# A change to a kernel

A Trainium2 kernel in Tile. Each change is traced through the code before it is run; then its result is given, and at the end why.

## The inputs

From the reference program:

~~~python
D_MODEL = 1024
BATCH = 1
SEQ = 1024
DEPTH = 1
DEC_BATCH = 8
DEC_SEQ = 8
PAST_LEN = 1024
PAGE_SIZE = 128
N_META = 16
ATTN_HEADS = 4
HEAD_DIM = 64
V_DIM = 2 * HEAD_DIM
ATTN_WIDTH = ATTN_HEADS * V_DIM
CONV_WIDTH = D_MODEL - ATTN_WIDTH
QK_COLS = ATTN_HEADS * 2 * HEAD_DIM
IN_COLS = 2 * QK_COLS + ATTN_WIDTH + 3 * CONV_WIDTH
CONV_K = 3
D_FF = 2816
Q_BLOCK = 128
RMS_EPS = 1e-6
SUBLN_EPS = 1e-5
NEG_INF = -1e30
kernel_name = "hymba_diffattn_shortconv_macaron_step"
_drawn_inputs = setup_inputs
def setup_inputs(seed: int = 0) -> dict:
    key = jax.random.key(seed)
    ks = jax.random.split(key, 32)
    n_pages = PAST_LEN // PAGE_SIZE
    n_used = DEC_BATCH * n_pages
    n_pool = n_used + n_used // 4
    f32 = jnp.float32
    def nrm(k, shape, scale):
        return jax.random.normal(k, shape, f32) * scale
    def gain(k):
        return 1.0 + nrm(k, (DEPTH, D_MODEL), 0.05)
    page_table = jax.random.permutation(ks[0], n_pool)[:n_used].reshape(DEC_BATCH, n_pages).astype(jnp.int32)
    return {
        "x_prompt": nrm(ks[1], (BATCH, SEQ, D_MODEL), 1.0),
        "x_sample": nrm(ks[2], (DEC_BATCH, DEC_SEQ, D_MODEL), 1.0),
        "cache_k": nrm(ks[3], (DEPTH, n_pool, PAGE_SIZE, ATTN_HEADS, 2, HEAD_DIM), 1.0),
        "cache_v": nrm(ks[4], (DEPTH, n_pool, PAGE_SIZE, ATTN_HEADS, V_DIM), 1.0),
        "state_conv": nrm(ks[5], (DEPTH, DEC_BATCH, CONV_K - 1, CONV_WIDTH), 1.0),
        "page_table": page_table,
        "meta_tokens": nrm(ks[6], (N_META, D_MODEL), 1.0),
        "ffn1_pre_g": gain(ks[7]),
        "ffn1_w_gate": nrm(ks[8], (DEPTH, D_MODEL, D_FF), D_MODEL ** -0.5),
        "ffn1_w_up": nrm(ks[9], (DEPTH, D_MODEL, D_FF), D_MODEL ** -0.5),
        "ffn1_w_down": nrm(ks[10], (DEPTH, D_FF, D_MODEL), D_FF ** -0.5),
        "ffn1_post_g": gain(ks[11]),
        "mix_pre_g": gain(ks[12]),
        "w_in": nrm(ks[13], (DEPTH, D_MODEL, IN_COLS), D_MODEL ** -0.5),
        "lambda_q1": nrm(ks[14], (DEPTH, HEAD_DIM), 0.1),
        "lambda_k1": nrm(ks[15], (DEPTH, HEAD_DIM), 0.1),
        "lambda_q2": nrm(ks[16], (DEPTH, HEAD_DIM), 0.1),
        "lambda_k2": nrm(ks[17], (DEPTH, HEAD_DIM), 0.1),
        "subln_g": 1.0 + nrm(ks[18], (DEPTH, V_DIM), 0.05),
        "conv_w": nrm(ks[19], (DEPTH, CONV_K, CONV_WIDTH), CONV_K ** -0.5),
        "w_out": nrm(ks[20], (DEPTH, D_MODEL, D_MODEL), D_MODEL ** -0.5),
        "mix_post_g": gain(ks[21]),
        "ffn2_pre_g": gain(ks[22]),
        "ffn2_w_gate": nrm(ks[23], (DEPTH, D_MODEL, D_FF), D_MODEL ** -0.5),
        "ffn2_w_up": nrm(ks[24], (DEPTH, D_MODEL, D_FF), D_MODEL ** -0.5),
        "ffn2_w_down": nrm(ks[25], (DEPTH, D_FF, D_MODEL), D_FF ** -0.5),
        "ffn2_post_g": gain(ks[26]),
    }
def setup_inputs(seed=0):
    import zlib
    import numpy as np
    out = dict(_drawn_inputs(seed))
    spreads = {}
    factors = {'lambda_q1': 8.0, 'subln_g': 2.692, 'ffn2_post_g': 3.556}
    for name, (base, spread) in spreads.items():
        noise = np.random.default_rng([zlib.crc32(name.encode()), seed]).standard_normal(out[name].shape)
        drawn = base * np.exp(spread * noise) if base else spread * noise
        out[name] = __import__('jax').numpy.asarray(drawn.astype(out[name].dtype))
    for name, factor in factors.items():
        out[name] = (out[name] * factor).astype(out[name].dtype)
    return out
~~~

## The kernel

This version passes the check below. Parts that the changes do not touch are left out, as marked.

~~~python
import math
from contextlib import ExitStack
import concourse.bass as bass
import concourse.tile as tile
from concourse import mybir
from concourse._compat import with_exitstack
F32 = mybir.dt.float32
F32R = mybir.dt.float32r
I32 = mybir.dt.int32
AF = mybir.ActivationFunctionType
ALU = mybir.AluOpType
AX = mybir.AxisListType
P = 128
D = 1024
C = D // P
N_META, SEQ = 16, 1024
TP = N_META + SEQ
DB, DT = 8, 8
TS = DB * DT
T = TP + TS
TG = [(0, 384), (384, 768), (768, 1104)]
H, DH, DV = 4, 64, 128
# ... lines 23 to 25 left out
PAGE, NPG = 128, 8
LAMBDA_INIT = 0.8 - 0.6 * math.exp(-0.0)
RMS_EPS, SUBLN_EPS = 1e-6, 1e-5
BW = 1104
# ... lines 30 to 32 left out
def hybrid_step(ctx: ExitStack, tc: tile.TileContext, ins, outs, n_pool, stop=None):
    nc = tc.nc
    pool = lambda name, bufs, space=None: ctx.enter_context(
        tc.tile_pool(name=name, bufs=bufs, **({"space": space} if space else {})))
    const = pool("const", 1)
    tmp = pool("tmp", 3)
# ... lines 39 to 53 stand in the diff
        uid[0] += 1
        return f"{s}_{uid[0]}"
# ... lines 56 to 65 stand in the diff
    onesD = cst[:, K_OND:K_OND + P]
    onesV = cst[:, K_ONV:K_ONV + P]
    gains = const.tile([P, 6, C], F32, name="gains")
    sync.dma_start(gains, ins["gains"])
    misc = const.tile([P, 13], F32, name="misc")
    sync.dma_start(misc, ins["misc"])
    lamv = tmp.tile([P, 4, DH], F32, tag="q", name="lamv", bufs=1)
    sync.dma_start(lamv, ins["lams"].to_broadcast([P, 4, DH]))
    pt = const.tile([1, DB * NPG], I32, name="pt")
    sync.dma_start(pt, ins["page_table"])
    G_F1PRE, G_F1POST, G_MPRE, G_MPOST, G_F2PRE, G_F2POST = range(6)
    for g in (G_F1POST, G_F2POST):
        nc.vector.tensor_scalar(gains[:, g, :], gains[:, g, :], 0.5, None, op0=ALU.mult)
    one = const.tile([1, 1], F32, name="one")
    nc.vector.memset(one, 1.0)
    sub_g = const.tile([P, 1], F32, name="sub_g")
    nc.vector.tensor_scalar(sub_g, misc[:, 12:13], 1.0 - LAMBDA_INIT, None, op0=ALU.mult)
    eps_r = const.tile([P, 1], F32, name="eps_r")
    nc.vector.memset(eps_r, RMS_EPS)
    eps_s = const.tile([P, 1], F32, name="eps_s")
    nc.vector.memset(eps_s, SUBLN_EPS)
    lt = tmp.tile([P, 2, DH], F32, tag="r", name="lt", bufs=2)
    nc.vector.tensor_tensor(lt, lamv[:, 0::2, :], lamv[:, 1::2, :], op=ALU.mult)
    ls = const.tile([P, 2], F32, name="ls")
    nc.vector.tensor_reduce(ls, lt, op=ALU.add, axis=AX.X)
    nc.scalar.activation(ls, ls, AF.Exp)
    lr = const.tile([P, 2], F32, name="lr")
    nc.vector.memset(lr[:, 0:1], 1.0)
    nc.vector.scalar_tensor_tensor(lr[:, 1:2], ls[:, 1:2], -LAMBDA_INIT, ls[:, 0:1],
                                   op0=ALU.add, op1=ALU.subtract)
    sgn = const.tile([P, 1], F32, name="sgn")
    nc.vector.scalar_tensor_tensor(sgn, cst[:, K_SGN + 1:K_SGN + 2], lr[:, 1:2],
                                   cst[:, K_SGN:K_SGN + 1], op0=ALU.mult, op1=ALU.add)
    x_spill = [dram.tile([P, C, b - a], F32, name=f"x_spill{i}") for i, (a, b) in enumerate(TG)]
    x_mid = [dram.tile([P, C, b - a], F32, name=f"x_mid{i}") for i, (a, b) in enumerate(TG)]
# ... lines 101 to 107 stand in the diff
        low_on.tensor_tensor(lo, raw, hi.bitcast(F32), op=ALU.subtract)
        return hi, lo
    def three(ps, lh, ll, rh, rl, first, last):
        nc.tensor.matmul(ps, lh, rh, start=first, stop=False)
        nc.tensor.matmul(ps, lh, rl, start=False, stop=False)
        nc.tensor.matmul(ps, ll, rh, start=False, stop=last)
# ... lines 114 to 120 stand in the diff
        nc.scalar.activation(q, ss_ps, AF.Ln, bias=eps_t)
# ... lines 122 to 129 stand in the diff
            nc.scalar.activation(ss, src, AF.Square)
        else:
            s = temp("sq", n)
            nc.scalar.activation(s, src, AF.Square)
            on.tensor_tensor(ss, ss, s, op=ALU.add)
    def mean_r(r, ss, n):
        ps = bank("st")[:, :n]
        nc.tensor.matmul(ps, onesD, ss, start=True, stop=True)
        return rsqrt(r, ps, n, eps_r, RMS_EPS)
    def norm_r(i, ss):
        n = TG[i][1] - TG[i][0]
        return mean_r(const.tile([P, n], F32, tag=f"R{i}", name=nm("R"), bufs=1), ss, n)
    def act_tiles(i):
        n = TG[i][1] - TG[i][0]
        return (act.tile([P, C, n], F32R, tag=f"ah{i}", name=nm("ah")),
                act.tile([P, C, n], F32R, tag=f"al{i}", name=nm("al")))
    def y_tile(i):
        return yp.tile([P, C, TG[i][1] - TG[i][0]], F32, tag=f"y{i}", name=nm("y"))
    def split_gain(ah, al, x, c, g):
        gc = gains[:, g, c:c + 1]
        nc.scalar.activation(ah[:, c, :], x, AF.Copy, scale=gc)
        nc.vector.scalar_tensor_tensor(al[:, c, :], x, gc, ah[:, c, :].bitcast(F32), op0=ALU.mult, op1=ALU.subtract)
    def junction(i, y, ss, res, g_post, g_pre, dst):
        n = TG[i][1] - TG[i][0]
        xs = []
        for c in range(C):
            xr = temp("xr", n)
            sync.dma_start(xr, res[:, c, :])
            xs.append(xr)
        r = mean_r(temp("r", n), ss, n)
        if g_pre is not None:
            ss2 = temp("ss", n)
            ah, al = act_tiles(i)
# ... lines 163 to 169 stand in the diff
            elif c % 2:
                sync.dma_start(dst[:, c - 1:c + 1, :], y[:, c - 1:c + 1, :])
        if g_pre is None:
            yield None
        else:
            sync.dma_start(dst, y)
            yield ah, al
            yield norm_r(i, ss2)
    class Inputs:
        def __init__(self):
            self.of = [None] * 3
        def __getitem__(self, i):
            return self.of[i]
        def halves(self, i, gen):
# ... lines 184 to 208 stand in the diff
            last = b == len(BLOCKS) - 1
# ... lines 210 to 233 stand in the diff
                t0, t1 = TG[i]
                ps = bank("dn")[:, :t1 - t0]
                s = slice(d * P, (d + 1) * P)
                for f in fs:
                    three(ps, wd[f][0][:, s], wd[f][1][:, s], hid[f][0][:, t0:t1], hid[f][1][:, t0:t1],
                          f == fs[0], f == fs[-1])
                if b == 0:
                    nc.scalar.activation(ys[i][:, d, :], ps, AF.Copy)
                else:
                    nc.vector.tensor_tensor(ys[i][:, d, :], ys[i][:, d, :], ps, op=ALU.add)
# ... lines 244 to 258 stand in the diff
                    for i in range(3):
                        down(i, d)
                        down(i, d + 1)
# ... lines 262 to 275 stand in the diff
                for d in range(C):
                    down(i, d)
                    sq_add(ss, ys[i][:, d, :], d == 0, n, nc.vector)
                gens.append(junction(i, ys[i], ss, res[i], g_post, g_pre, dst[i]))
            for i in range(3):
                if fetch:
                    part(first, second, nxt, gens, i)
                else:
                    first(i)
                    second(i)
                    next(gens[i])
        return nxt, gens, pre
    fetch_ffn = lambda w: lambda: [split_unit(w[0, x], nc.gpsimd) for x in range(2)]
    pre = fetch_ffn(ins["w1_gu"])()
    def enter(i):
        n = TG[i][1] - TG[i][0]
        x = y_tile(i)
        ah, al = act_tiles(i)
        ss = temp("ss", n)
        for c in range(C):
            sync.dma_start(x[:, c, :], ins[f"x{i}"][:, c, :])
            split_gain(ah, al, x[:, c, :], c, G_F1PRE)
            sq_add(ss, x[:, c, :], c == 0, n, nc.gpsimd)
        yield ah, al
        yield norm_r(i, ss)
    a, gens = Inputs(), [enter(i) for i in range(3)]
# ... lines 302 to 328 stand in the diff
            for m in range(2):
                r = slice(m * DH, (m + 1) * DH)
                nc.vector.tensor_copy(qs[r, u, :, m * 8:m * 8 + 8], x[r, TP:T].rearrange("p (b q) -> p b q", b=DB))
        else:
            nc.vector.tensor_copy(ks[:, u - 4, :], x[:, T - 80:T])
            sync.dma_start(outs["k_t"][u - 4], x[:, :T])
    def load_qk(h, new):
        q1, kh, kl = [], [], []
        for m in range(2):
            raws = []
            for u in (h, 4 + h):
                raw = raw_tile(TP)
                for half in range(2):
                    sync.dma_start(raw[half * DH:(half + 1) * DH, :], qk_spill[u, m * DH:(m + 1) * DH, :])
                raws.append(raw)
            q = new()
            nc.scalar.activation(q, raws[0], AF.Copy)
            nc.gpsimd.tensor_tensor(q[DH:P, :], raws[0][DH:P, :], q[DH:P, :].bitcast(F32), op=ALU.subtract)
            k_, l_ = new(), new()
            nc.scalar.activation(k_, raws[1], AF.Copy)
            nc.gpsimd.tensor_tensor(l_, raws[1], k_.bitcast(F32), op=ALU.subtract)
            q1.append(q)
            kh.append(k_)
            kl.append(l_)
        return q1, (kh, kl)
    vt = [yp.tile([P, n, 512], F32R, tag=f"y{i}", name=f"vt{i}") for i, n in enumerate((6, 6, 5))]
    v_low8 = const.tile([P, 512], F32R, name="v_low8")
    v_new = const.tile([P, 512], F32, name="v_new")
    def v_of(j, low):
        x = 2 * j + low
        return v_low8 if x == 17 else vt[x // 6][:, x % 6, :]
    def v_proj():
        units = [split_unit(w_in[8 + u], nc.gpsimd) for u in range(4)]
        for j in range(9):
            t0, t1 = j * P, min((j + 1) * P, T)
            i = t0 // 384
            n = t1 - t0
            o = t0 - TG[i][0]
            ps = bank("mm")[:n]
            for c in range(C):
                wh, wl = units[c // 2]
                s = slice((c % 2) * 512, (c % 2) * 512 + 512)
                xh, xl = a[i][0][:, c, o:o + n], a[i][1][:, c, o:o + n]
                nc.tensor.matmul(ps, xh, wh[:, s], start=(c == 0), stop=False)
                nc.tensor.matmul(ps, xh, wl[:, s], start=False, stop=False)
                nc.tensor.matmul(ps, xl, wh[:, s], start=False, stop=(c == C - 1))
            v = v_new if j == 8 else work()[:, :512]
            rt = bank("dn")
            nc.tensor.matmul(rt[:n, 0:1], a[i][2][0:1, o:o + n], one, start=True, stop=True)
            rc = small.tile([P, 1], F32, tag="rc", name=nm("rc"))
            nc.vector.tensor_copy(rc[:n], rt[:n, 0:1])
            nc.scalar.activation(v[:n], ps, AF.Copy, scale=rc[:n])
            sync.dma_start(outs["v"][t0:t1, :], v[:n])
            vh, vl = v_of(j, 0)[:n], v_of(j, 1)[:n]
# ... lines 383 to 421 stand in the diff
        sq = temp("sq", n)
# ... lines 423 to 429 stand in the diff
    def prompt_jobs(h, qk):
        he = slice(h * DV, (h + 1) * DV)
        pairs = {}
        def scores(qi):
            (q1, (kh, kl)) = qk[h]
            rows = N_META if qi == 0 else P
            q0 = 0 if qi == 0 else N_META + (qi - 1) * P
# ... lines 437 to 443 stand in the diff
                    k0, k1 = cuts[x], cuts[x + 1]
                    ps = bank("qk")[:rows, :k1 - k0]
                    lt = q1[m][:, q0:q0 + rows]
                    nc.tensor.matmul(ps, lt, kh[m][:, k0:k1], start=True, stop=False)
                    nc.tensor.matmul(ps, lt, kl[m][:, k0:k1], start=False, stop=True)
                    if x == npc - 1:
                        if qi == 0:
# ... lines 451 to 455 left out
                    nc.vector.tensor_tensor_reduce(p[m][:rows, k0:k1], ps, mk, scale=DH ** -0.5, scalar=-3e38,
                                                   op0=ALU.add, op1=ALU.max, accum_out=mx[:rows, m, x:x + 1])
            return rows, nk, npc, p, mx
        def weights(got):
            rows, nk, npc, p, mx = got
            nm_ = small.tile([P, 2], F32, tag="nm", name=nm("nm"))
            nc.vector.tensor_reduce(nm_[:rows], mx[:rows, :, :npc], op=ALU.max, axis=AX.X, negate=True)
            sm = small.tile([P, 2], F32, tag="sm", name=nm("sm"))
# ... lines 464 to 467 left out
            nc.vector.tensor_tensor(sm[:rows], sm[:rows], lr[:rows], op=ALU.mult)
            nc.gpsimd.tensor_scalar(p[1][:rows, :nk], p[1][:rows, :nk], sm[:rows, 1:2], 1.0, op0=ALU.mult, op1=ALU.mult)
            nc.vector.scalar_tensor_tensor(p[0][:rows, :nk], p[0][:rows, :nk], sm[:rows, 0:1], p[1][:rows, :nk],
                                           op0=ALU.mult, op1=ALU.add)
            return p[0]
# ... lines 473 to 479 stand in the diff
            pairs[pr] = tiles
            zero = lambda ap: nc.gpsimd.memset(ap.bitcast(F32), 0.0)
            for x in (0, 2):
                zero(tiles[qa // 2][:, x + qa % 2, lead:lead + P])
                zero(tiles[qb // 2][:N_META, x + qb % 2, lead:lead + P])
                if pr == 0:
                    zero(tiles[0][:, x:x + 2, 0:lead])
                    zero(tiles[1][:N_META, x, 0:lead])
            return tiles
        def flip(aw, qi):
            pr = max(qi - 1, 0) // 2
            rows = N_META if qi == 0 else P
            if qi == 0 or (qi % 2 and pr):
                halves(pr)
            tiles = pairs[pr]
            off = 0 if qi == 0 else (N_META if pr == 0 else 0) + (qi - 1) % 2 * P
            def out(ps, j0, n, kr):
                for j in range(j0, j0 + n, 2):
# ... lines 498 to 501 left out
                    nc.scalar.activation(dh, src, AF.Copy)
                    nc.vector.tensor_tensor(dl, src, dh.bitcast(F32), op=ALU.subtract)
            for j0 in range(0, qi, 4):
                js = range(j0, min(j0 + 4, qi))
                ps = bank("fl")
# ... lines 507 to 510 left out
            ps = bank("fl")
            nc.tensor.transpose(ps[:N_META, :rows], aw[:rows, qi * P:qi * P + N_META], ident[:rows, :rows])
            t = tiles[qi // 2]
            dh, dl = t[:N_META, qi % 2, off:off + rows], t[:N_META, 2 + qi % 2, off:off + rows]
            nc.scalar.activation(dh, ps[:N_META, :rows], AF.Copy)
            nc.vector.tensor_tensor(dl, ps[:N_META, :rows], dh.bitcast(F32), op=ALU.subtract)
            if qi and qi % 2 == 0:
                w = 272 if pr == 0 else 256
                po = bank("po")[:, :w]
                for j in range(qi + 1):
                    t, jj = tiles[j // 2], j % 2
                    kr = N_META if j == qi else P
                    three(po, v_of(j, 0)[:kr, he], v_of(j, 1)[:kr, he], t[:kr, jj, :w], t[:kr, 2 + jj, :w],
                          j == 0, j == qi)
                c0 = 0 if pr == 0 else N_META + pr * 256
# ... lines 526 to 542 stand in the diff
                n = 512 if x < 2 else 80
                if x < 2:
                    for g in range(4):
                        for h in range(H):
                            nc.tensor.matmul(ps[32 * h:32 * h + 32, g * P:(g + 1) * P], qs[:, h, b, :],
                                             kt[4 * x + g][:, h * P:(h + 1) * P],
                                             start=True, stop=True, tile_position=(0, 32 * h))
                    mk = cst[:, K_MASK:K_MASK + 1].to_broadcast([P, n])
                else:
                    for h in range(H):
                        nc.tensor.matmul(ps[32 * h:32 * h + 32, :80], qs[:, h, b, :], ks[:, h, :],
                                         start=True, stop=True, tile_position=(0, 32 * h))
# ... lines 555 to 561 stand in the diff
            nm_ = small.tile([P, 2], F32, tag="nm", name=nm("nm"))
            nc.vector.tensor_reduce(nm_[:, 0:1], mx[:, 0, :3], op=ALU.max, axis=AX.X, negate=True)
            sm = small.tile([P, 2], F32, tag="sm", name=nm("sm"))
            nc.scalar.activation(p[:, :1104], p[:, :1104], AF.Exp, bias=nm_[:, 0:1], accum_out=sm[:, 0:1])
            nc.vector.reciprocal(sm[:, 0:1], sm[:, 0:1])
            nc.vector.tensor_tensor(sm[:, 0:1], sm[:, 0:1], sgn, op=ALU.mult)
            comb = small.tile([P, 32], F32, tag="comb", name=nm("comb"), bufs=2)
            nc.vector.tensor_scalar(comb, cst[:, K_E:K_E + 32], sm[:, 0:1], None, op0=ALU.mult)
            ps = bank("sa")
# ... lines 571 to 577 stand in the diff
        def values(at):
            pv = bank("sa")
            for r in range(2):
                for g in range(4):
                    j = 4 * r + g
# ... lines 583 to 589 stand in the diff
            ps = bank("sa")
            for h in range(H):
                nc.tensor.matmul(ps[:, h * 8:h * 8 + 8], ob[:, h * DV:(h + 1) * DV], cst[:, K_SEL + 8 * h:K_SEL + 8 * h + 8],
                                 start=True, stop=True)
            nc.vector.tensor_copy(o_s[:, :, b, :], ps[:, :32].rearrange("p (h q) -> p h q", h=H))
            if b == DB - 1:
# ... lines 596 to 678 stand in the diff
    ins = {k: nc.dram_tensor(f"in_{k}", v.shape, mybir.dt.from_np(v.dtype), kind="ExternalInput").ap()
           for k, v in arrays.items()}
    shapes = {"k_t": (H, P, T), "v": (T, 512), "conv_p": (4, P, 2), "conv_s": (4, P, DB, 2)}
    shapes |= {f"y{i}": (P, C, b - a) for i, (a, b) in enumerate(TG)}
    outs = {k: nc.dram_tensor(f"out_{k}", s, F32, kind="ExternalOutput").ap() for k, s in shapes.items()}
    with tile.TileContext(nc, schedule_with_timeline_sim=True) as tc:
        hybrid_step(tc, ins, outs, n_pool)
    return nc
def _lay_out(np, i):
    f = np.float32
    g = lambda a: np.ascontiguousarray(a)
    x = np.concatenate([i["meta_tokens"], i["x_prompt"][0], i["x_sample"].reshape(TS, D)], 0)
    xt = x.T.reshape(C, P, T).transpose(1, 0, 2)
    a = {f"x{n}": g(xt[:, :, t0:t1]) for n, (t0, t1) in enumerate(TG)}
    cols = lambda w: w.reshape(C, P, -1, P).transpose(2, 1, 0, 3).reshape(-1, P, 1024)
# ... lines 694 to 696 left out
    w = i["w_in"][0]
    v = w[:, 1024:1536].reshape(4, 2, P, 512).transpose(0, 2, 1, 3).reshape(4, P, 1024)
    a["w_in"] = g(np.concatenate([cols(w[:, :1024]), v, cols(w[:, 1536:])], 0))
    a["w_out"] = g(cols(i["w_out"][0]))
    a["gains"] = g(np.stack([i[k][0].reshape(C, P).T for k in
# ... lines 702 to 705 left out
    a["page_table"] = g(i["page_table"].reshape(1, DB * NPG))
    n_pool = i["cache_k"].shape[1]
    a["cache_k"] = g(i["cache_k"][0].reshape(n_pool, PAGE, H, P).transpose(0, 3, 2, 1).reshape(n_pool, P, 512))
    a["cache_v"] = g(i["cache_v"][0].reshape(n_pool, PAGE, 512))
# ... lines 710 to 731 left out
def kernel(**inputs):
# ... lines 733 to 739 left out
    kt = g("k_t").transpose(2, 0, 1).reshape(T, H, 2, DH)
    v = g("v").reshape(T, H, DV)
    cp = g("conv_p").transpose(2, 0, 1).reshape(2, 512)
    cs = g("conv_s").transpose(2, 3, 0, 1).reshape(DB, 2, 512)
# ... lines 744 to 747 left out
~~~

## The check

Each version is built for the chip and then run in the instruction-level simulator with its race detector on. The run must end, and the outputs must be finite and agree with the reference within bounds. A version can fail by a data race, a semaphore race, a deadlock, NaN or inf, wrong values, a read of memory that it has not written, or a refusal by the build. The simulator fills memory that was never written with NaN and refuses most reads of bytes that still belong to an earlier tile. Tile gives a tile its slot at its first write; tiles of one tag take their slots in the order in which the code first writes them, while other ready work may be reordered; a deadlock over slots is found when the kernel is built.

## Change 1, to the kernel above

~~~diff
--- before.py
+++ after.py
@@ -39,15 +39,21 @@
     small = pool("small", 3)
     yp = pool("yp", 1)
     hs = pool("hs", 5)
+    rawp = pool("raw", 2)
     dram = pool("dram", 1, bass.MemoryType.DRAM)
-    def phase(name):
-        guards = [tc.tile_pool(name=name, bufs=1, reuse_waits="tile"),
-                  tc.tile_pool(name=name + "_ps", bufs=1, space=bass.MemoryType.PSUM, reuse_waits="tile")]
-        return guards, *[g.__enter__() for g in guards]
-    def leave(guards):
-        for g in reversed(guards):
+    def enter_pool(name, space=bass.MemoryType.SB):
+        guard = tc.tile_pool(name=name, bufs=1, space=space, reuse_waits="tile")
+        return guard, guard.__enter__()
+    def enter_psum(name, **banks):
+        guard, p = enter_pool(name, bass.MemoryType.PSUM)
+        return guard, (p, banks)
+    def leave(*guards):
+        for g in guards:
             g.__exit__(None, None, None)
-    guards, act, psum = phase("in")
+    FFN_BANKS = {"mm": 4, "dn": 3, "st": 1}
+    ps_guard, psum = enter_psum("ps_in", **FFN_BANKS)
+    act_guard, act = enter_pool("act_in")
+    w_guard, wp = enter_pool("w_in")
     sync = nc.sync
     uid = [0]
     def nm(s):
@@ -56,10 +62,13 @@
     def work(dt=F32):
         return hs.tile([P, BW], dt, tag="hs", name=nm("w"))
     def raw_tile(n=1024):
-        return act.tile([P, n], F32, tag="raw", name=nm("raw"), bufs=2)
-    BANKS = {"mm": 4, "dn": 3, "st": 1, "qk": 3, "fl": 2, "po": 2, "sa": 1}
+        return rawp.tile([P, TP], F32, tag="raw", name=nm("raw"))[:, :n]
+    W_BUFS = [8]
+    def w_tile():
+        return wp.tile([P, 1024], F32R, tag="w", name=nm("w"), bufs=W_BUFS[0])
     def bank(tag):
-        return psum.tile([P, 512], F32, tag=tag, name=nm(tag), bufs=BANKS[tag])
+        p, banks = psum
+        return p.tile([P, 512], F32, tag=tag, name=nm(tag), bufs=banks[tag])
     cst = const.tile([P, K_W], F32, name="cst")
     sync.dma_start(cst, ins["consts"])
     ident = cst[:, K_ID:K_ID + P]
@@ -101,7 +110,7 @@
     qk_spill = dram.tile([8, P, TP], F32, name="qk_spill")
     oc_spill = dram.tile([8, P, T], F32, name="oc_spill")
     def split_unit(src, low_on, view=None):
-        hi, lo = [act.tile([P, 1024], F32R, tag="w", name=nm("w"), bufs=8) for _ in range(2)]
+        hi, lo = w_tile(), w_tile()
         raw = raw_tile()
         sync.dma_start(raw, src)
         nc.scalar.activation(hi, raw, AF.Copy)
@@ -114,7 +123,7 @@
     TMP = {"q": 1, "r": 2, "sq": 2, "ss": 3, "xr": 3}
     def temp(tag, n):
         return tmp.tile([P, 384], F32, tag=tag, name=nm(tag), bufs=TMP[tag])[:, :n]
-    def rsqrt(r, ss_ps, n, eps_t, eps, load=True):
+    def rsqrt(r, ss_ps, n, eps_t, eps, load=True, on=nc.vector):
         q = temp("q", n)
         if load:
             tc.keep_in_program_order(nc.scalar.preload_act_table_set("natural_log_exp_and_others"))
@@ -122,8 +131,8 @@
         nc.scalar.activation(r, q, AF.Exp, scale=-0.5)
         nc.scalar.activation(q, r, AF.Square)
         nc.vector.scalar_tensor_tensor(q, ss_ps, eps, q, op0=ALU.add, op1=ALU.mult)
-        nc.gpsimd.tensor_scalar(q, q, -0.5, 1.5, op0=ALU.mult, op1=ALU.add)
-        nc.gpsimd.tensor_tensor(r, r, q, op=ALU.mult)
+        on.tensor_scalar(q, q, -0.5, 1.5, op0=ALU.mult, op1=ALU.add)
+        on.tensor_tensor(r, r, q, op=ALU.mult)
         return r
     def sq_add(ss, src, first, n, on):
         if first:
@@ -163,7 +172,7 @@
         for c in range(C):
             x = y[:, c, :]
             nc.vector.scalar_tensor_tensor(x, x, gains[:, g_post, c:c + 1], r, op0=ALU.mult, op1=ALU.mult)
-            (nc.gpsimd if g_pre is not None or c % 2 else nc.vector).tensor_tensor(x, x, xs[c], op=ALU.add)
+            (nc.gpsimd if g_pre is not None or c % 4 else nc.vector).tensor_tensor(x, x, xs[c], op=ALU.add)
             if g_pre is not None:
                 split_gain(ah, al, x, c, g_pre)
                 sq_add(ss2, x, c == 0, n, nc.vector if c % 2 else nc.gpsimd)
@@ -184,25 +193,31 @@
             self.of[i] = next(gen)
         def rms(self, i, gen):
             self.of[i] += (next(gen),)
-    def meet(a, gens, run, units):
-        u0, u1 = units
-        run(0, u0)
+    def products(i, ws):
+        ps = [bank("mm")[:, :TG[i][1] - TG[i][0]] for _ in ws]
+        for c in range(C):
+            s = slice(c * P, (c + 1) * P)
+            for p_, w in zip(ps, ws):
+                three(p_, w[0][:, s], w[1][:, s], a[i][0][:, c, :], a[i][1][:, c, :], c == 0, c == C - 1)
+        return ps
+    def meet(gens, run, n):
+        run(0, [0])
+        a.halves(2, gens[2])
         a.rms(1, gens[1])
-        run(0, u1)
-        a.halves(2, gens[2])
-        run(1, u0)
-        run(1, u1)
+        run(0, [1])
+        run(1, [0, 1])
+        for i in range(2):
+            run(i, range(2, n))
         a.rms(2, gens[2])
-        run(2, u0)
-        run(2, u1)
-    def part(first, second, a, gens, i):
+        run(2, range(n))
+    def part(first, second, nxt, gens, i):
         first(i)
         if i:
-            a.halves(i - 1, gens[i - 1])
+            nxt.halves(i - 1, gens[i - 1])
         if i == 2:
-            a.rms(0, gens[0])
+            nxt.rms(0, gens[0])
         second(i)
-    def ffn(a, gens, pre, w_gu, w_dn, g_post, g_pre, res, dst, fetch):
+    def ffn(gens, pre, w_gu, w_dn, g_post, g_pre, res, dst, fetch):
         ys = [y_tile(i) for i in range(3)]
         f0 = 0
         for b, nb in enumerate(BLOCKS):
@@ -210,24 +225,18 @@
             fs = range(f0, f0 + nb)
             f0 += nb
             gu, sg, wd = {}, {}, {}
-            hid = {f: (work(F32R), work(F32R)) for f in fs}
-            def product(i, w):
-                ps = bank("mm")[:, :TG[i][1] - TG[i][0]]
-                for c in range(C):
-                    s = slice(c * P, (c + 1) * P)
-                    three(ps, w[0][:, s], w[1][:, s], a[i][0][:, c, :], a[i][1][:, c, :], c == 0, c == C - 1)
-                return ps
-            def gate(i, f, w):
+            hid = {}
+            def gate(i, f, pg):
                 t0, t1 = TG[i]
                 g = sg[f][:, t0:t1]
-                nc.vector.tensor_tensor(g, product(i, w), a[i][2], op=ALU.mult)
+                nc.vector.tensor_tensor(g, pg, a[i][2], op=ALU.mult)
                 nc.scalar.activation(g, g, AF.Silu)
                 nc.gpsimd.tensor_tensor(g, g, a[i][2], op=ALU.mult)
-            def up(i, f, w):
+            def up(i, f, pu):
                 t0, t1 = TG[i]
                 v = sg[f][:, t0:t1]
                 hh, hl = hid[f][0][:, t0:t1], hid[f][1][:, t0:t1]
-                nc.vector.tensor_tensor(v, v, product(i, w), op=ALU.mult)
+                nc.vector.tensor_tensor(v, v, pu, op=ALU.mult)
                 nc.scalar.activation(hh, v, AF.Copy)
                 nc.vector.tensor_tensor(hl, v, hh.bitcast(F32), op=ALU.subtract)
             def down(i, d):
@@ -244,15 +253,25 @@
             def w_down(f):
                 wd[f] = split_unit(w_dn[f * P:(f + 1) * P, :], nc.vector)
             if not last:
-                for f in fs:
-                    sg[f] = work()
-                    if f == 0:
-                        meet(a, gens, lambda i, u: (up if u else gate)(i, 0, pre[u]), (0, 1))
-                    else:
-                        for x, run in ((0, gate), (1, up)):
-                            w = split_unit(w_gu[f, x], nc.gpsimd)
-                            for i in range(3):
-                                run(i, f, w)
+                todo = [(f, x) for f in fs for x in range(2)]
+                if b == 0:
+                    head, todo = todo[:3], todo[3:]
+                    hid[0] = work(F32R), work(F32R)
+                    sg[0], sg[1] = work(), work()
+                    pre += [split_unit(w_gu[f, x], nc.gpsimd) for f, x in head[2:]]
+                    def run(i, us):
+                        for u, ps in zip(us, products(i, [pre[u] for u in us])):
+                            f, x = head[u]
+                            (gate, up)[x](i, f, ps)
+                    meet(gens, run, 3)
+                for f, x in todo:
+                    w = split_unit(w_gu[f, x], nc.gpsimd)
+                    if f not in sg:
+                        sg[f] = work()
+                    if x and f not in hid:
+                        hid[f] = work(F32R), work(F32R)
+                    for i in range(3):
+                        (gate, up)[x](i, f, products(i, [w])[0])
                 for f in fs:
                     w_down(f)
                 for d in range(0, C, 2):
@@ -262,14 +281,15 @@
                 continue
             for f in fs:
                 sg[f] = work()
+                hid[f] = work(F32R), work(F32R)
                 gu[f] = [split_unit(w_gu[f, x], nc.gpsimd) for x in range(2)]
                 w_down(f)
             pre = fetch() if fetch else None
             nxt, gens = Inputs(), []
             def first(i):
                 for f in fs:
-                    gate(i, f, gu[f][0])
-                    up(i, f, gu[f][1])
+                    gate(i, f, products(i, [gu[f][0]])[0])
+                    up(i, f, products(i, [gu[f][1]])[0])
             def second(i):
                 n = TG[i][1] - TG[i][0]
                 ss = temp("ss", n)
@@ -302,27 +322,20 @@
     a.halves(0, gens[0])
     a.halves(1, gens[1])
     a.rms(0, gens[0])
-    a, gens, pre = ffn(a, gens, pre, ins["w1_gu"], ins["w1_dn"], G_F1POST, G_MPRE,
+    a, gens, pre = ffn(gens, pre, ins["w1_gu"], ins["w1_dn"], G_F1POST, G_MPRE,
                        [ins[f"x{i}"] for i in range(3)], x_spill,
                        lambda: [split_unit(ins["w_in"][u], nc.gpsimd) for u in range(2)])
     w_in = ins["w_in"]
     qs = const.tile([P, H, DB, 32], F32, name="qs")
     nc.gpsimd.memset(qs, 0.0)
     ks = const.tile([P, H, 80], F32, name="ks")
-    def proj(u, w=None):
-        wh, wl = w or split_unit(w_in[u], nc.gpsimd)
-        def run(i):
-            t0, t1 = TG[i]
-            ps = bank("mm")[:, :t1 - t0]
-            for c in range(C):
-                s = slice(c * P, (c + 1) * P)
-                three(ps, wh[:, s], wl[:, s], a[i][0][:, c, :], a[i][1][:, c, :], c == 0, c == C - 1)
-            return ps
-        return run
+    def proj(u):
+        w = split_unit(w_in[u], nc.gpsimd)
+        return lambda i: products(i, [w])[0]
     def prompt_part(i):
         return TG[i][0], min(TG[i][1], TP)
-    def qk_part(i, x, run):
-        nc.vector.tensor_tensor(x[:, TG[i][0]:TG[i][1]], run(i), a[i][2], op=ALU.mult)
+    def qk_part(i, x, ps):
+        nc.vector.tensor_tensor(x[:, TG[i][0]:TG[i][1]], ps, a[i][2], op=ALU.mult)
     def qk_store(u, x):
         sync.dma_start(qk_spill[u], x[:, :TP])
         if u < 4:
@@ -383,39 +396,44 @@
             nc.vector.tensor_copy(vh, v[:n])
             nc.gpsimd.tensor_tensor(vl, v[:n], vh.bitcast(F32), op=ALU.subtract)
     def conv_chunk(j):
-        rc, rh, rb = proj(16 + j), proj(20 + j), proj(12 + j)
         u = work()
         us = tmp.tile([P, DB, 10], F32, tag="us", name=nm("us"), bufs=1)
         nc.gpsimd.memset(u[:, 0:2], 0.0)
         sync.dma_start(us[:, :, 0:2], ins["state"][j])
-        co = work()
         taps = [misc[:, j * 3 + t:j * 3 + t + 1] for t in range(3)]
+        width = lambda i: TG[i][1] - TG[i][0]
+        gate = [temp("xr", width(i)) for i in range(3)]
+        for unit, x in ((16 + j, 0), (20 + j, 1)):
+            get = proj(unit)
+            for i in range(3):
+                ps, g = get(i), gate[i]
+                if x == 0:
+                    nc.scalar.activation(g, ps, AF.Copy)
+                    nc.gpsimd.tensor_tensor(g, g, a[i][2], op=ALU.mult)
+                else:
+                    nc.vector.tensor_tensor(g, g, ps, op=ALU.mult)
+        get = proj(12 + j)
         for i in range(3):
             T0, T1 = TG[i]
             t0, t1 = prompt_part(i)
             n = t1 - t0
-            pc = rc(i)
-            R = a[i][2]
-            cs = temp("xr", T1 - T0)
-            nc.scalar.activation(cs, pc, AF.Copy)
-            nc.gpsimd.tensor_tensor(cs, cs, R, op=ALU.mult)
-            ph = rh(i)
-            nc.vector.tensor_tensor(cs, cs, ph, op=ALU.mult)
-            nc.gpsimd.tensor_tensor(u[:, 2 + t0:2 + t1], cs[:, :n], R[:, :n], op=ALU.mult)
+            R, g = a[i][2], gate[i]
+            nc.gpsimd.tensor_tensor(u[:, 2 + t0:2 + t1], g[:, :n], R[:, :n], op=ALU.mult)
             y = temp("ss", T1 - T0)
             nc.vector.tensor_scalar(y[:, :n], u[:, t0:t1], taps[0], None, op0=ALU.mult)
             for t in (1, 2):
                 nc.vector.scalar_tensor_tensor(y[:, :n], u[:, t0 + t:t1 + t], taps[t], y[:, :n], op0=ALU.mult, op1=ALU.add)
             if i == 2:
                 v3 = lambda ap: ap.rearrange("p (b q) -> p b q", b=DB)
-                nc.vector.tensor_tensor(us[:, :, 2:10], v3(cs[:, n:n + TS]), v3(R[:, n:n + TS]), op=ALU.mult)
+                nc.vector.tensor_tensor(us[:, :, 2:10], v3(g[:, n:n + TS]), v3(R[:, n:n + TS]), op=ALU.mult)
                 yy = v3(y[:, n:n + TS])
                 nc.vector.tensor_scalar(yy, us[:, :, 0:8], taps[0], None, op0=ALU.mult)
                 for t in (1, 2):
                     nc.vector.scalar_tensor_tensor(yy, us[:, :, t:t + 8], taps[t], yy, op0=ALU.mult, op1=ALU.add)
             nc.gpsimd.tensor_tensor(y, y, R, op=ALU.mult)
-            nc.vector.tensor_tensor(co[:, T0:T1], y, rb(i), op=ALU.mult)
-        sync.dma_start(oc_spill[4 + j], co[:, :T])
+            co = temp("xr", T1 - T0)
+            nc.vector.tensor_tensor(co, y, get(i), op=ALU.mult)
+            sync.dma_start(oc_spill[4 + j][:, T0:T1], co)
         sync.dma_start(outs["conv_p"][j], u[:, TP:TP + 2])
         sync.dma_start(outs["conv_s"][j], us[:, :, 8:10])
     def sub_norm(po, n, dst):
@@ -423,7 +441,7 @@
         nc.scalar.activation(sq, po, AF.Square)
         ps = bank("po")[:, :n]
         nc.tensor.matmul(ps, onesV, sq, start=True, stop=True)
-        r = rsqrt(temp("r", n), ps, n, eps_s, SUBLN_EPS, load=False)
+        r = rsqrt(temp("r", n), ps, n, eps_s, SUBLN_EPS, load=False, on=nc.gpsimd)
         o = temp("xr", n)
         nc.vector.scalar_tensor_tensor(o, po, sub_g, r, op0=ALU.mult, op1=ALU.mult)
         sync.dma_start(dst, o)
@@ -437,7 +455,7 @@
             nk = N_META + qi * P
             npc = -(-nk // 512)
             cuts = [(nk * x // npc) // 16 * 16 for x in range(npc)] + [nk]
-            p = [act.tile([P, TP], F32, tag="p", name=nm("p"), bufs=4) for _ in range(2)]
+            p = [act.tile([P, TP], F32, tag="p", name=nm("p"), bufs=8) for _ in range(2)]
             mx = small.tile([P, 2, 4], F32, tag="mx", name=nm("mx"), bufs=4)
             for m in range(2):
                 for x in range(npc):
@@ -473,7 +491,7 @@
         def halves(pr):
             qa, qb = 2 * pr + 1, 2 * pr + 2
             lead = N_META if pr == 0 else 0
-            new = lambda: act.tile([P, 1088], F32R, tag="at", name=nm("at"), bufs=5)
+            new = lambda: act.tile([P, 1088], F32R, tag="at", name=nm("at"), bufs=7)
             if h and pr % 2:
                 new = lambda: work(F32R)[:, :1088]
             tiles = [new().rearrange("p (j q) -> p j q", j=4) for _ in range(-(-(qb + 1) // 2))]
@@ -526,17 +544,17 @@
                 sub_norm(po, w, oc_spill[h][:, c0:c0 + w])
         return [(lambda _, qi=qi: scores(qi), weights, lambda aw, qi=qi: flip(aw, qi)) for qi in range(9)]
     def page(b, g, cache, tag, bufs):
-        t = act.tile([P, 512], F32, tag=tag, name=nm(tag), bufs=bufs)
+        t = wp.tile([P, 512], F32, tag=tag, name=nm(tag), bufs=bufs)
         idx = t[0:1, 0:1].bitcast(I32)
-        nc.vector.tensor_copy(idx, pt[0:1, b * NPG + g:b * NPG + g + 1])
+        nc.gpsimd.tensor_copy(idx, pt[0:1, b * NPG + g:b * NPG + g + 1])
         pg = sync.value_load(idx, min_val=0, max_val=n_pool - 1)
         sync.dma_start(t, cache[bass.ds(pg, 1)].rearrange("o p f -> (o p) f"))
         return t
     def sample_jobs(b):
         vt = []
         def scores(_):
-            kt = [page(b, g, ins["cache_k"], "kp", 4) for g in range(NPG)]
-            p = act.tile([P, BW], F32, tag="sp", name=nm("sp"), bufs=1)
+            kt = [page(b, g, ins["cache_k"], "kp", 2) for g in range(NPG)]
+            p = work()
             mx = small.tile([P, 2, 4], F32, tag="mx", name=nm("mx"), bufs=4)
             for x in range(3):
                 ps = bank("sa")
@@ -555,7 +573,7 @@
                     mk = cst[:, K_MNEW + b * 80:K_MNEW + b * 80 + 80]
                 nc.vector.tensor_tensor_reduce(p[:, 512 * x:512 * x + n], ps[:, :n], mk, scale=DH ** -0.5, scalar=-3e38,
                                                op0=ALU.add, op1=ALU.max, accum_out=mx[:, 0, x:x + 1])
-            vt.extend(page(b, g, ins["cache_v"], "vp", 8) for g in range(NPG))
+            vt.extend(page(b, g, ins["cache_v"], "vp", 5) for g in range(NPG))
             return p, mx
         def weights(got):
             p, mx = got
@@ -571,7 +589,7 @@
             for j in range(9):
                 kr = P if j < 8 else 80
                 nc.tensor.matmul(ps[:kr, 32 * j:32 * j + 32], p[:, P * j:P * j + kr], comb, start=True, stop=True)
-            at = act.tile([P, 9, 32], F32, tag="sat", name=nm("sat"), bufs=1)
+            at = wp.tile([P, 9, 32], F32, tag="sat", name=nm("sat"), bufs=1)
             nc.vector.tensor_copy(at[:, 0:8, :], ps[:, 0:256].rearrange("p (j q) -> p j q", q=32))
             nc.vector.tensor_copy(at[:80, 8, :], ps[:80, 256:288])
             return at
@@ -583,7 +601,7 @@
                     nc.tensor.matmul(pv[32 * g:32 * g + 32, :], at[:, j, :], vt[j],
                                      start=(r == 0), stop=(r == 1 and g > 0), tile_position=(0, 32 * g))
             nc.tensor.matmul(pv[0:32, :], at[:80, 8, :], v_new[:80, :], start=False, stop=True, tile_position=(0, 0))
-            ob = act.tile([P, 512], F32, tag="sob", name=nm("sob"), bufs=1)
+            ob = work()[:, :512]
             nc.scalar.activation(ob, pv, AF.Copy)
             return ob
         def gather(ob):
@@ -596,83 +614,97 @@
                 sub_norm(o_s.rearrange("p h b q -> p (h b q)"), 256,
                          oc_spill[0:4, :, TP:T].rearrange("h p t -> p h t"))
         return [scores, weights, values, gather]
-    x2, run2 = [work(), work()], [proj(u, pre[u]) for u in range(2)]
-    meet(a, gens, lambda i, u: qk_part(i, x2[u], run2[u]), (0, 1))
+    xq = [work() for _ in range(4)]
+    pre += [split_unit(w_in[u], nc.gpsimd) for u in (2, 3)]
+    def run(i, us):
+        for u, ps in zip(us, products(i, [pre[u] for u in us])):
+            qk_part(i, xq[u], ps)
+    meet(gens, run, 4)
     for u in range(8):
-        x = x2[u] if u < 2 else work()
-        if u >= 2:
-            run = proj(u)
+        if u >= 4:
+            xq.append(work())
+            get = proj(u)
             for i in range(3):
-                qk_part(i, x, run)
-        qk_store(u, x)
+                qk_part(i, xq[u], get(i))
+        qk_store(u, xq[u])
     v_proj()
-    for j in range(4):
-        conv_chunk(j)
-    leave(guards)
-    guards, act, psum = phase("mix")
-    new_qk = lambda: act.tile([P, TP], F32R, tag="qk", name=nm("qk"), bufs=8)
-    places = [work] * 5 + [lambda dt: new_qk()]
-    qk = {0: load_qk(0, lambda: places.pop(0)(F32R)[:, :TP])}
+    leave(w_guard, ps_guard)
+    ps_guard, psum = enter_psum("ps_conv", mm=4, sa=2, po=2)
+    w_guard, wp = enter_pool("w_conv")
+    W_BUFS[0] = 4
     tc.keep_in_program_order(nc.scalar.preload_act_table_set("natural_log_exp_and_others"))
-    o_s = temp("ss", 256).rearrange("p (h b q) -> p h b q", h=H, b=DB)
-    jobs = {}
-    for h in range(H):
-        for qi, job in enumerate(prompt_jobs(h, qk)):
-            jobs.setdefault(9 * h + qi, []).append(job)
-    for b in range(DB):
-        jobs.setdefault(1 + 3 * b, []).append(sample_jobs(b))
-    running, step = [], 0
-    while running or jobs:
-        for h in range(1, H):
-            if step == 9 * h - 5:
-                qk[h] = load_qk(h, new_qk)
+    o_s = const.tile([P, 256], F32, name="o_s").rearrange("p (h b q) -> p h b q", h=H, b=DB)
+    running, todo = [], [sample_jobs(b) for b in range(DB)]
+    def advance(running, new):
         nxt = []
-        for job, got in running + [(j, None) for j in jobs.pop(step, [])]:
+        for job, got in running + [(j, None) for j in new]:
             got = job[0](got)
             if job[1:]:
                 nxt.append((job[1:], got))
-        running = nxt
-        step += 1
-    leave(guards)
-    guards, act, psum = phase("out")
+        return nxt
+    for j in range(4):
+        for _ in range(2):
+            running = advance(running, [todo.pop(0)])
+            running = advance(running, [])
+        conv_chunk(j)
+    while running:
+        running = advance(running, [])
+    leave(w_guard, act_guard, ps_guard)
+    ps_guard, psum = enter_psum("ps_mix", qk=4, fl=2, po=2)
+    act_guard, act = enter_pool("mix")
+    new_qk = lambda: act.tile([P, TP], F32R, tag="qk", name=nm("qk"), bufs=9)
+    places = [work] * 5 + [lambda dt: new_qk()]
+    qk = {0: load_qk(0, lambda: places.pop(0)(F32R)[:, :TP])}
+    jobs = [job for h in range(H) for job in prompt_jobs(h, qk)]
+    for step, job in enumerate(jobs):
+        if step % 9 == 4 and step // 9 + 1 < H:
+            qk[step // 9 + 1] = load_qk(step // 9 + 1, new_qk)
+        running = advance(running, [job])
+    while running:
+        running = advance(running, [])
+    leave(act_guard, ps_guard)
+    ps_guard, psum = enter_psum("ps_out", **FFN_BANKS)
+    act_guard, act = enter_pool("act_out")
+    w_guard, wp = enter_pool("w_out")
+    W_BUFS[0] = 8
     order = [4, 5, 6, 7, 0, 1, 2, 3]
-    ma = []
-    for i, (t0, t1) in enumerate(TG):
-        ah, al = act_tiles(i)
-        for k in order:
-            raw = raw_tile()[:, :t1 - t0]
-            sync.dma_start(raw, oc_spill[k][:, t0:t1])
-            nc.scalar.activation(ah[:, k, :], raw, AF.Copy)
-            nc.vector.tensor_tensor(al[:, k, :], raw, ah[:, k, :].bitcast(F32), op=ALU.subtract)
-        ma.append((ah, al))
+    ma = [act_tiles(i) for i in range(3)]
+    for k in order:
+        raw = work()
+        sync.dma_start(raw, oc_spill[k])
+        for i, (t0, t1) in enumerate(TG):
+            hi, lo = ma[i][0][:, k, :], ma[i][1][:, k, :]
+            nc.scalar.activation(hi, raw[:, t0:t1], AF.Copy)
+            nc.vector.tensor_tensor(lo, raw[:, t0:t1], hi.bitcast(F32), op=ALU.subtract)
     ys = [y_tile(i) for i in range(3)]
     ss = [temp("ss", b - a_) for a_, b in TG]
-    def out_proj(i, d, w):
+    def out_proj(i, ds, ws):
         n = TG[i][1] - TG[i][0]
-        ps = bank("mm")[:, :n]
+        ps = [bank("mm")[:, :n] for _ in ds]
         for x, k in enumerate(order):
             s = slice(k * P, (k + 1) * P)
-            three(ps, w[0][:, s], w[1][:, s], ma[i][0][:, k, :], ma[i][1][:, k, :], x == 0, x == C - 1)
-        nc.scalar.activation(ys[i][:, d, :], ps, AF.Copy)
-        sq_add(ss[i], ys[i][:, d, :], d == 0, n, nc.vector)
-    for d in range(4):
-        w = split_unit(ins["w_out"][d], nc.gpsimd)
+            for p_, w in zip(ps, ws):
+                three(p_, w[0][:, s], w[1][:, s], ma[i][0][:, k, :], ma[i][1][:, k, :], x == 0, x == C - 1)
+        for d, p_ in zip(ds, ps):
+            nc.scalar.activation(ys[i][:, d, :], p_, AF.Copy)
+            sq_add(ss[i], ys[i][:, d, :], d == 0, n, nc.vector)
+    w_out = lambda ds: [split_unit(ins["w_out"][d], nc.gpsimd) for d in ds]
+    for ds in ([0, 1], [2, 3], [4]):
+        ws = w_out(ds)
         for i in range(3):
-            out_proj(i, d, w)
-    wo = {d: split_unit(ins["w_out"][d], nc.gpsimd) for d in range(4, C)}
+            out_proj(i, ds, ws)
+    wo = w_out([5, 6, 7])
     pre = fetch_ffn(ins["w2_gu"])()
     a, gens = Inputs(), []
     def first(i):
-        for d in (4, 5):
-            out_proj(i, d, wo[d])
+        out_proj(i, [5], wo[:1])
     def second(i):
-        for d in (6, 7):
-            out_proj(i, d, wo[d])
+        out_proj(i, [6, 7], wo[1:])
         gens.append(junction(i, ys[i], ss[i], x_spill[i], G_MPOST, G_F2PRE, x_mid[i]))
     for i in range(3):
         part(first, second, a, gens, i)
-    ffn(a, gens, pre, ins["w2_gu"], ins["w2_dn"], G_F2POST, None, x_mid, [outs[f"y{i}"] for i in range(3)], None)
-    leave(guards)
+    ffn(gens, pre, ins["w2_gu"], ins["w2_dn"], G_F2POST, None, x_mid, [outs[f"y{i}"] for i in range(3)], None)
+    leave(w_guard, act_guard, ps_guard)
 def _launch(arrays, n_pool):
     import concourse.bacc as bacc
     nc = bacc.Bacc("TRN2", target_bir_lowering=False, num_devices=1)
~~~

### Trace

**Step 1. Inventory, in diff order.**
- Pools: `phase` becomes `enter_pool`/`enter_psum`. SBUF pools are `act` and `wp`; new `rawp` has 2 buffers of `[P, TP]`. PSUM tables: `FFN_BANKS` 4+3+1, conv 4+2+2, mix 4+2+2.
- `raw_tile`, `w_tile`, `bank`: new sources. `W_BUFS` is 8, then 4, then 8.
- `rsqrt`: the last two operations default to VectorE; `sub_norm` keeps GpSimd.
- `junction`: final adds go to VectorE on `c % 4 == 0`.
- `products`, `meet`, `part`, `ffn`: several units share one pass; `a` is the enclosing variable.
- `proj`, `qk_part`: new call shapes.
- `conv_chunk`: three `xr` gates held, `co` per group.
- Mix: `p` 4→8 buffers, `at` 5→7, `qk` 8→9.
- Samples: `kp` 4→2, `vp` 8→5, `p` and `ob` to `hs`, index copy to GpSimd, jobs moved beside conv.
- `o_s`: to `const`. Output phase: loads through `work()`, `out_proj` over lists.

**Step 2. Are bank tags present when asked for?** The first phase uses `mm`, `dn`, `st`; `v_proj` asks for `dn` before `leave(w_guard, ps_guard)`. The conv phase asks for `mm`, `sa`, and `po` in the last gather's `sub_norm`: all in `mm=4, sa=2, po=2`. The mix asks for `qk`, `fl`, `po`. Output again uses `FFN_BANKS`. Each table sums to 8 banks.

**Step 3. Pool exits.** SBUF order is `act_in`, `w_in`; `w_in` leaves first, then `w_conv` enters above `act_in`, and `leave(w_guard, act_guard, ps_guard)` unwinds those two. `ps_in` leaves while the later `act_in` stays open, but they are different memories, and PSUM holds one phase pool at a time. Whether the builder demands nesting across memories is not printed. That, and the name `bass.MemoryType.SB`, stay as residual risk.

**Step 4. Space.** Before, the mix `act` held p 16512, at 21760, qk 33024, kp 8192, vp 16384, sat 1152, sob 2048, sp 4416, raw 8256: 111744 bytes. Now the first phase holds activations 70656, w 32768 and raw 8256: 111680. `o_s` adds 1024 elsewhere, so the peak grows 960 bytes. Conv `wp` is 16384+4096+10240+1152 = 31872, below 32768. The mix is 33024+30464+37152 = 100640 plus raw. `K_W` is left out, so no total can be formed; growth is small.

**Step 5. Does `a` name the right inputs?** During the first `ffn`, `a` is the `enter` object. In the last block `part` fills `nxt`, while `products` still reads the old `a`. Rebinding occurs at `a, gens, pre = ffn(...)`, before the second `meet`. In the output phase `a = Inputs()` precedes `part`. In `meet`, `run(0, [0])` needs halves and R of group 0, given earlier; group 1 gets R before `run(1, [0, 1])`; group 2 gets halves, then `a.rms(2, gens[2])`, before `run(2, range(n))`.

**Step 6. `ss` slots with `halves(2)` ahead of `rms(1)`.** Live then: group 1's `ss2`, group 2's `ss`, group 2's `ss2`. That is three, and `TMP` gives 3. `st` has one bank, and each `mean_r` finishes with its bank in `rsqrt`.

**Step 7. FFN block 0.** `head` is (0,0), (0,1), (1,0): six `w` tiles of 8. (1,1) takes the last two. BLOCKS is left out; five `hs` slots suit two units. First writes: `sg[0]`, `hid[0]` pair, `sg[1]` make four; `hid[1]` takes the fifth slot and, after `up(2, 0)` last reads it, `sg[0]`'s. No later instruction is needed for that release. `gate` on unit 2 writes `sg[1]`, and (1,1) finds it.

**Step 8. Four-unit QK meet.** `pre` holds four units, eight `w` tiles. `run(2, range(4))` takes four `mm` banks, exactly four; earlier banks are freed by `qk_part` on VectorE, needing no later matmul. Each accumulation group has its own bank, so one group's start flag cannot clear another's bits, which the Trainium skill's PSUM page describes per 2 KiB bank and quadrant. `xq` takes four of five `hs` slots; u=4 takes the fifth.

**Step 9. Does conv exhaust `xr`?** Three gates fill three slots, and `co` is a fourth tile. For i=0 the last reader of `gate[0]` is `nc.gpsimd.tensor_tensor(u[:, 2 + t0:2 + t1], g[:, :n], ...)`, earlier than `co`'s write. Trip 1 frees `gate[1]`; trip 2's last reader is the `us` product, also before `co`. Arithmetic: copy C, times R, times H, then times R into `u`: the same product as before. Groups 0:384, 384:768, 768:1104 fill all of `oc_spill[4 + j]`.

**Step 10. Sample pages.** `kp` has two slots for eight pages. Page 2 waits for page 0, read by the first four matmuls of x=0; page 7 waits for page 5, read in order in x=1. No circle. `vp[5]` waits for `vt[0]`, read first in `values(b)`, which needs scores and weights only, not later V pages. Program order from `advance`: scores 0; weights 0; values 0, scores 1; gather 0, weights 1; conv 0. `values(b)` therefore precedes all of `scores(b+1)`, so `vp`, `sat` and `sa` reuse goes forward; the last trip ends in the `while running` drain. The index copy on GpSimd has both operands in SBUF, so the skill's bar on GpSimd in PSUM is not touched; `value_load`'s dependency goes through the same tile.

**Step 11. Who writes before the reads?** `qs`, `ks` come from `qk_store`, and `v_new` from `v_proj`, all before the first sample. `p` gets columns 0:512, 512:1024, 1024:1104, exactly what Exp reads. `o_s` is filled by eight gathers before `sub_norm`. The Ln/Exp table preload moves before conv, and conv activations are Copy, Square, Ln and Exp; the skill's ScalarE page puts exp and ln in one set and copy in every set.

**Step 12. Mix.** `halves(3)` needs five tiles and pair 2 holds four of seven; pair 2's last read is in `flip` for qi=6, before qi=7 calls `halves(3)`. `load_qk` still falls at steps 4, 13, 22; head 2 may wait for head 1's tiles, which free without it. Prompt columns 0:272 then 256 at a time reach 1040; samples fill the rest of `oc_spill[0:4]`.

**Step 13. Output.** `oc_spill[k]` is `[P, 1104]`, equal to `work()`. w tiles: [0,1] four, [2,3] four, [4] two, [5,6,7] six; the second `pre` unit waits for unit 5, released in `first(2)`, before `meet` needs it. `wo[:1]` is d=5 and `wo[1:]` is 6, 7. `ys` and `ss` receive d=0 first.

**Step 14. Weighing.** No ordering, slot or value fault is found. The riskiest new access is `co` in the fourth `xr` tile, closed by the gate read into `u`; then `vp` at five, closed by `values(b)` reading `vt[0]` without needing later V pages, and by values preceding the next scores. Pool exit rules and the unseen constant total are the remaining doubt. The forecast is a pass.

Verdict before the run: it passes the check (chance of passing: 77 in 100).

### Result

The version passed the check.

## Why change 1 passed

A near version deadlocked:

~~~text
DeadlockException: Deadlock detected!
Tile us_1081_9427 (needed by I-9429, InstDMACopy from kernel.py::403) is waiting for a slot of tag 'us' of pool 'tmp' (bufs=1); all of that tag's slots are held by us_994_8585.
Tile raw_1076_9416 (needed by I-9417, InstDMACopy from kernel.py::115) is waiting for a slot of tag 'raw' of pool 'raw' (bufs=2); all of that tag's slots are held by raw_1073_9410, raw_992_8580.
Tile w_990_8578 (needed by I-8582, InstActivation from kernel.py::116) is waiting for a slot of tag 'w' of pool 'w_conv' (bufs=4); all of that tag's slots are held by w_984_8566, w_985_8567, w_987_8572, w_988_8573.
[cut]
~~~

From that version to this one (the hunks that bear on the fault; one other is left out):

~~~diff
--- before.py
+++ after.py
@@ -397,5 +397,4 @@
             nc.gpsimd.tensor_tensor(vl, v[:n], vh.bitcast(F32), op=ALU.subtract)
     def conv_chunk(j):
-        rc, rh, rb = proj(16 + j), proj(20 + j), proj(12 + j)
         u = work()
         us = tmp.tile([P, DB, 10], F32, tag="us", name=nm("us"), bufs=1)
@@ -403,16 +402,22 @@
         sync.dma_start(us[:, :, 0:2], ins["state"][j])
         taps = [misc[:, j * 3 + t:j * 3 + t + 1] for t in range(3)]
+        width = lambda i: TG[i][1] - TG[i][0]
+        gate = [temp("xr", width(i)) for i in range(3)]
+        for unit, x in ((16 + j, 0), (20 + j, 1)):
+            get = proj(unit)
+            for i in range(3):
+                ps, g = get(i), gate[i]
+                if x == 0:
+                    nc.scalar.activation(g, ps, AF.Copy)
+                    nc.gpsimd.tensor_tensor(g, g, a[i][2], op=ALU.mult)
+                else:
+                    nc.vector.tensor_tensor(g, g, ps, op=ALU.mult)
+        get = proj(12 + j)
         for i in range(3):
             T0, T1 = TG[i]
             t0, t1 = prompt_part(i)
             n = t1 - t0
-            pc = rc(i)
-            R = a[i][2]
-            cs = temp("xr", T1 - T0)
-            nc.scalar.activation(cs, pc, AF.Copy)
-            nc.gpsimd.tensor_tensor(cs, cs, R, op=ALU.mult)
-            ph = rh(i)
-            nc.vector.tensor_tensor(cs, cs, ph, op=ALU.mult)
-            nc.gpsimd.tensor_tensor(u[:, 2 + t0:2 + t1], cs[:, :n], R[:, :n], op=ALU.mult)
+            R, g = a[i][2], gate[i]
+            nc.gpsimd.tensor_tensor(u[:, 2 + t0:2 + t1], g[:, :n], R[:, :n], op=ALU.mult)
             y = temp("ss", T1 - T0)
             nc.vector.tensor_scalar(y[:, :n], u[:, t0:t1], taps[0], None, op0=ALU.mult)
@@ -428,5 +433,5 @@
             nc.gpsimd.tensor_tensor(y, y, R, op=ALU.mult)
             co = temp("xr", T1 - T0)
-            nc.vector.tensor_tensor(co, y, rb(i), op=ALU.mult)
+            nc.vector.tensor_tensor(co, y, get(i), op=ALU.mult)
             sync.dma_start(oc_spill[4 + j][:, T0:T1], co)
         sync.dma_start(outs["conv_p"][j], u[:, TP:TP + 2])
~~~

Conv runs with `W_BUFS[0] = 4`, and `split_unit` takes two `w` tiles, so two units fit.

The near version began with `rc, rh, rb = proj(16 + j), proj(20 + j), proj(12 + j)`: six tiles. The message shows `w_990_8578` waiting while `w_984_8566`, `w_985_8567`, `w_987_8572` and `w_988_8573`, the first two units, hold every slot. Those units are read until `rc(2)` and `rh(2)`, but the loop calls `rb(0)`, which needs the third unit, before `rc(1)`. By the stated rule that tiles of one tag are first written in code order, the `mm` bank of `rb(0)` must be written before that of `rc(1)`. So the holders cannot finish: likely the whole cycle. The `raw_992_8580` and `us_994_8585` holds fit it, being that third unit's raw tile and the stalled chunk's `us`.

The passing version calls `get = proj(unit)` and runs `for i in range(3)` through that unit before the next; `get = proj(12 + j)` comes last. Each unit's reads precede, in code, the write needing its slots. The cost is three held `gate` tiles in `xr`; `co` reuses each after its reader into `u`, or, for the last group, also into `us`.

On a chip. No chip run of this version is shown, and a pass in the simulator leaves that open.

The trace in hindsight. The outcome was right, but no step counted `w` slots in conv: step 9 tested only `xr`, and step 14 named `co` riskiest, missing the place where the near version broke.

Step 4 has wrong numbers, since TP is 1040 and a row is 4160 bytes. "p 16512" is 16640, "qk 33024" is 33280 and "raw 8256" is 8320. Thus "111744 bytes" is 112192, "111680" is 111744, and the mix's "100640" is 101184. With `o_s`, "grows 960 bytes" is 576.

The pass settles pool exit order, `bass.MemoryType.SB` and the space total. Step 7 leaned on BLOCKS, which is left out.

To carry over. When a pool's buffer count is cut, count the tiles each caller holds together, and check that a holder's last read does not come, in code order, after a use that needs the next tile of that tag and that the read cannot be reordered ahead of, as in the near version through the code order of the `mm` banks.
